# A change to a kernel

A Trainium2 kernel in Tile. Each change is traced through the code before it is run; then its result is given, and at the end why.

## The inputs

From the reference program:

~~~python
D_MODEL = 1024
BATCH = 1
SEQ = 512
DEPTH = 1
GRID_W = 64
HEAD_DIM = 64
N_Q_HEADS = 8
N_KV_HEADS = 2
GQA_GROUP = N_Q_HEADS // N_KV_HEADS
ATTN_W = N_Q_HEADS * HEAD_DIM
KV_W = N_KV_HEADS * HEAD_DIM
Q_BLOCK = 128
ROPE_THETA = 10000.0
SSD_HEAD_DIM = 64
SSD_HEADS = 8
SSD_W = SSD_HEADS * SSD_HEAD_DIM
SSD_GROUPS = 2
HEADS_PER_GROUP = SSD_HEADS // SSD_GROUPS
D_STATE = 64
D_CONV = 7
CONV_CH = SSD_W + 2 * SSD_GROUPS * D_STATE
CHUNK = 128
SPLIT_SIZES = (ATTN_W, KV_W, KV_W, SSD_W, CONV_CH, 2 * SSD_HEADS, 2 * D_MODEL)
IN_PROJ = sum(SPLIT_SIZES)
N_EXPERT_GROUPS = 4
EXPERTS_PER_GROUP = 4
N_EXPERTS = N_EXPERT_GROUPS * EXPERTS_PER_GROUP
TOP_K_IN_GROUP = 2
D_EXPERT = 512
EPS = 1e-6
kernel_name = "hybrid_gqa_ssd_hiermoe_block"
_drawn_inputs = setup_inputs
def setup_inputs(seed: int = 0) -> dict:
    key = jax.random.key(seed)
    ks = jax.random.split(key, 24)
    f32 = jnp.float32
    L = DEPTH
    def nrm(k, shape, fan_in):
        return jax.random.normal(k, shape, f32) * (fan_in ** -0.5)
    def gain(k, shape):
        return 1.0 + 0.02 * jax.random.normal(k, shape, f32)
    dt0 = jnp.exp(jax.random.uniform(ks[9], (L, 2, SSD_HEADS), f32, math.log(1e-3), math.log(1e-1)))
    dt_bias = dt0 + jnp.log(-jnp.expm1(-dt0))
    return {
        "x": jax.random.normal(ks[0], (BATCH, SEQ, D_MODEL), f32),
        "norm_mix_w": gain(ks[1], (L, D_MODEL)),
        "w_in": nrm(ks[2], (L, D_MODEL, IN_PROJ), D_MODEL),
        "b_gate": 0.02 * jax.random.normal(ks[3], (L, 2 * D_MODEL), f32),
        "q_norm_w": gain(ks[4], (L, HEAD_DIM)),
        "k_norm_w": gain(ks[5], (L, HEAD_DIM)),
        "w_attn_o": nrm(ks[6], (L, ATTN_W, D_MODEL), ATTN_W),
        "conv_w": nrm(ks[7], (L, D_CONV, CONV_CH), D_CONV),
        "conv_b": 0.02 * jax.random.normal(ks[8], (L, CONV_CH), f32),
        "dt_bias": dt_bias,
        "a_log": jnp.log(jax.random.uniform(ks[10], (L, 2, SSD_HEADS), f32, 1.0, 16.0)),
        "d_skip": 1.0 + 0.1 * jax.random.normal(ks[11], (L, SSD_HEADS), f32),
        "ssd_norm_w": gain(ks[12], (L, SSD_W)),
        "w_ssd_o": nrm(ks[13], (L, SSD_W, D_MODEL), SSD_W),
        "w_out": nrm(ks[14], (L, D_MODEL, D_MODEL), D_MODEL),
        "norm_ffn_w": gain(ks[15], (L, D_MODEL)),
        "w_router_group": nrm(ks[16], (L, D_MODEL, N_EXPERT_GROUPS), D_MODEL),
        "b_router_group": 0.01 * jax.random.normal(ks[17], (L, N_EXPERT_GROUPS), f32),
        "w_router_expert": nrm(ks[18], (L, D_MODEL, N_EXPERTS), D_MODEL),
        "b_router_expert": 0.01 * jax.random.normal(ks[19], (L, N_EXPERTS), f32),
        "w1": nrm(ks[20], (L, N_EXPERTS, D_MODEL, D_EXPERT), D_MODEL),
        "w3": nrm(ks[21], (L, N_EXPERTS, D_MODEL, D_EXPERT), D_MODEL),
        "w2": nrm(ks[22], (L, N_EXPERTS, D_EXPERT, D_MODEL), D_EXPERT),
    }
def setup_inputs(seed=0):
    import zlib
    import numpy as np
    out = dict(_drawn_inputs(seed))
    spreads = {}
    factors = {'b_gate': 4.849,
     'q_norm_w': 8.0,
     'k_norm_w': 8.0,
     'norm_ffn_w': 2.86,
     'b_router_group': 4.088,
     'b_router_expert': 8.0}
    for name, (base, spread) in spreads.items():
        noise = np.random.default_rng([zlib.crc32(name.encode()), seed]).standard_normal(out[name].shape)
        drawn = base * np.exp(spread * noise) if base else spread * noise
        out[name] = __import__('jax').numpy.asarray(drawn.astype(out[name].dtype))
    for name, factor in factors.items():
        out[name] = (out[name] * factor).astype(out[name].dtype)
    return out
~~~

## The kernel

This version passes the check below. Parts that the changes do not touch are left out, as marked.

~~~python
import math
from collections import deque
from contextlib import ExitStack
import numpy as np
import concourse.bass as bass
import concourse.tile as tile
from concourse import mybir
from concourse._compat import with_exitstack
F32 = mybir.dt.float32
F32R = mybir.dt.float32r
BF16 = mybir.dt.bfloat16
I32 = mybir.dt.int32
AF = mybir.ActivationFunctionType
ALU = mybir.AluOpType
AX = mybir.AxisListType
PSUM = bass.MemoryType.PSUM
P = 128
S = 512
D = 1024
NT = S // P
KD = D // P
NH = 8
HD = 64
# ... lines 24 to 26 left out
C_ID, C_IO, C_TOK, C_TC = 0, 128, 256, 260
C_TF, C_TB, C_TS = 268, 396, 524
# ... lines 29 to 46 left out
DLAT = 1.0
URGENT = -2000
SAME = {"dve": 0.13, "act": 0.06, "pool": 0.06}
PSB = {"mm": 2, "sc": 3, "tp": 2, "ac": 1}
CAP = 96
RN = 32
NR = CAP // RN
NQ = 4
# ... lines 55 to 60 stand in the diff
TABLE = 1.28
PL = -1486
PWO = -1166
PWE = 4323
# ... lines 65 to 69 left out
PGP = 1500
# ... lines 71 to 73 left out
def constants():
# ... lines 75 to 77 left out
    c[:, C_TF:C_TF + P] = p[:, None] <= p[None, :]
    c[:, C_TB:C_TB + P] = p[:, None] >= p[None, :]
    c[:, C_TS:C_TS + P] = p[:, None] < p[None, :]
    c[:, C_IO:C_IO + P] = p[None, :]
# ... lines 82 to 88 stand in the diff
    ang_r = (tok // 64).astype(np.float32)[:, None] * inv[None, :]
    ang_c = (tok % 64).astype(np.float32)[:, None] * inv[None, :]
    cos = np.concatenate([np.cos(ang_r)] * 2 + [np.cos(ang_c)] * 2, axis=1)
    sin = np.concatenate([-np.sin(ang_r), np.sin(ang_r), -np.sin(ang_c), np.sin(ang_c)], axis=1)
# ... lines 93 to 95 left out
class Late:
    def __init__(self, make, *a, **kw):
        self.make, self.tile = lambda: make(*a, **kw), None
# ... lines 99 to 102 left out
class Plan:
    def __init__(self, engines, pools):
        self.free, self.todo, self.tag, self.busy, self.table = dict(engines), [], None, {}, None
        self.pools = {k: [0.0] * n for k, n in pools.items()}
    def job(self, engine, us, emit, after=(), take=(), free=(), prio=0, lat=None, tab=None, duty=1.0):
        j = [engine, us, emit, list(after), list(take), list(free), prio, len(self.todo), None,
             LAT if lat is None else lat, self.tag, tab, duty]
        self.todo.append(j)
        return j
    def chain(self, engine, steps, after=(), take=(), free=(), prio=0):
        for i, (us, f, *e) in enumerate(steps):
            after = [self.job(e[0] if e else engine, us, f, after, take if i == 0 else (),
                              free if i == len(steps) - 1 else (), prio, tab=e[1] if len(e) > 1 else None)]
        return after[0]
    def release(self, j, names):
        j[5] += names
    def give(self, names, after):
        return self.job("any", 0.0, lambda: None, after, free=names, lat=0.0)
# ... lines 121 to 179 left out
def tile_block(ctx: ExitStack, tc: tile.TileContext, x, norm_mix_w, w_in, b_gate, q_norm_w, k_norm_w,
# ... lines 181 to 184 left out
    V, A, T, G = nc.vector, nc.scalar, nc.tensor, nc.gpsimd
    x, out = x[0], out[0]
    ctx.enter_context(tc.manual_schedule(engines={nc.sync.engine}))
    cp = ctx.enter_context(tc.tile_pool(name="cp", bufs=1))
    tiny = ctx.enter_context(tc.tile_pool(name="tiny", bufs=2))
    rawp = ctx.enter_context(tc.tile_pool(name="rawp", bufs=NB_RAW))
    whl = ctx.enter_context(tc.tile_pool(name="whl", bufs=NB_WHL))
    psp = ctx.enter_context(tc.tile_pool(name="psp", bufs=2, space=PSUM))
    h2_d = tc.dram_tile([S, D], F32, name="h2_d")
# ... lines 194 to 197 left out
    def pool(name, side=None):
        st = ExitStack()
        p = st.enter_context(tc.tile_pool(name=name, bufs=1, side=side, reuse_waits="tile"))
        return p, st
    def alloc(pl_, tag, kb, bufs):
        def f(nm, dt=F32, pat=None, **kw):
# ... lines 204 to 207 left out
    def rsqrt(y, v, n, eps=EPS):
        st = [(0.2, lambda: G.tensor_scalar(v, v, eps, None, op0=ALU.add), "pool")] if eps else []
        return st + [(0.3 + 0.165 * n, lambda: G.tensor_tensor(y, v, mhalf[:, 0:n], op=ALU.pow), "pool")]
    whl2, lp, wcount = [], [], [0]
# ... lines 212 to 226 left out
    ap1 = ctx.enter_context(tc.tile_pool(name="ap1", bufs=1, reuse_waits="tile"))
    a8 = alloc(ap1, "a8", 8, 4)
    qp, qp_x = pool("qp")
    a4 = alloc(qp, "a4", 4, NA4)
    def a2(nm, dt=F32, pat=None, **kw):
# ... lines 232 to 236 left out
    job = plan.job
# ... lines 238 to 240 left out
        if nm not in t_:
# ... lines 242 to 252 left out
    cst = cp.tile([P, C_TF], F32, name="cst")
# ... lines 254 to 293 left out
        j_ = job("pool", 1.03, lambda a=a, b=b, src=src: prm_load(a, b, src), prio=-800)
# ... lines 295 to 324 left out
    for i, nm in enumerate(LOADS.split()):
        kind, n = nm[0], int(nm[1:])
# ... lines 327 to 333 left out
        j_ = job("pe", 0.107, lambda: warm(1), [j_fv] + [j_] * (n > 0), ["ac"] * (n == 0), ["ac"] * (n == WARM - 1), prio=-50)
# ... lines 335 to 348 left out
        G.tensor_tensor(xts[t], xts[t], nmw, op=ALU.mult)
# ... lines 350 to 362 left out
    j_ = None
    for t in range(NT):
        o = PN[t]
        j_ = job("act", 1.04, lambda t=t: n_sq(t), [ld["x%d" % t]], prio=o)
        if t in POOLX:
            k_ = job("pool", 2.3, lambda t=t: n_w(t), [j_, ld["c3"]], prio=o + 1)
        j_ = plan.chain("dve", n_rs(t), [j_], prio=o)
# ... lines 370 to 385 left out
    def kv_lo(i):
        V.tensor_tensor(t_["kv", i][1], t_["kvr", i], t_["kv", i][0].bitcast(F32), op=ALU.subtract)
    def q_whi(i):
        w_ = [tl("qw%s%d" % (x_, i // 2), g8, F32R, K8, k=4) for x_ in "hl"]
        t_["qw", i] = [x_[:, i % 2 * 2:i % 2 * 2 + 2, :] for x_ in w_]
        A.activation(t_["qw", i][0], t_["qr", i], AF.Copy)
    def q_wlo(i):
        V.tensor_tensor(t_["qw", i][1], t_["qr", i], t_["qw", i][0].bitcast(F32), op=ALU.subtract)
# ... lines 394 to 404 left out
    def kv_lo_out(t):
        bk = t_["kvb", t]
        V.tensor_tensor(v_s[:, t, :, 64:128], bk[:, 128:256].rearrange("p (g d) -> p g d", g=2),
                        v_s[:, t, :, 0:64].bitcast(F32), op=ALU.subtract)
        V.tensor_tensor(dtr[:, t, :], bk[:, 256:272], prm[:, 0:16], op=ALU.add)
# ... lines 410 to 419 left out
        j_ = job("act", 0.77, lambda i=i: kv_hi(i), [ld["k%d" % i]], prio=PKV + i)
        j_w["k", i] = job("dve", 0.92, lambda i=i: kv_lo(i), [j_], free=["raw"], prio=PKV + i)
    for i in range(4):
        j_ = job("act", 0.95, lambda i=i: q_whi(i), [ld["q%d" % i]], prio=PQW + i)
# ... lines 424 to 427 left out
        j_ = None
# ... lines 429 to 432 left out
        k_ = job("act", 0.32, lambda t=t: kv_hi_out(t), [j_], prio=o)
        kvo = job("dve", 0.3, lambda t=t: kv_lo_out(t), [k_, j_prm[0]], free=["sc"], prio=o)
        done["dtr"] = done.get("dtr", []) + [kvo]
        j_ = None
# ... lines 437 to 447 left out
    def rope_w():
        wv_ = prm[:, 32:160].rearrange("p (j a b c) -> p j a b c", j=2, a=2, b=2)
        st = [(0.2, lambda: G.tensor_scalar(prm[:, 32:96], prm[:, 32:96], 1.0 / math.sqrt(HD), None, op0=ALU.mult))]
        st += [(0.2, lambda b=b: G.tensor_copy(wsw.rearrange("p j (a b c) -> p j a b c", a=2, b=2)[:, :, :, b, :],
                                               wv_[:, :, :, 1 - b, :])) for b in range(2)]
        for j in range(2):
            for src, b0, dst in ((prm[:, 32 + 64 * j:96 + 64 * j], 0, wc), (wsw[:, j, :], 256, ws)):
                st.append((0.65, lambda src=src, b0=b0, dst=dst, j=j: G.tensor_tensor(
                    dst[:, j], cs_t[:, b0:b0 + 256].rearrange("p (t d) -> p t d", t=NT),
                    src.unsqueeze(1).to_broadcast([P, NT, HD]), op=ALU.mult)))
        return st
# ... lines 459 to 461 left out
    def rows_t():
        t_["pst"] = bank("tp", "pst")
        T.transpose(t_["pst"][:, :P], rows, ident)
    def rows_out():
# ... lines 466 to 478 stand in the diff
    j_rope = plan.chain("pool", rope_w(), [j_prm[2], j_prm[3], ld["c0"]], prio=PR)
    j_ = job("dve", 0.3, skip_w, [ld["rows"], ld["c2"]], prio=-120)
    j_ = job("pe", 0.11, rows_t, [j_], ["tp"], prio=-120)
    j_pc = job("dve", 0.2, rows_out, [j_], free=["tp"], prio=-120)
# ... lines 483 to 488 left out
    def k_rs(t):
        return [(0.74, lambda: V.reduce_sum(ssq[:, t, :], t_["sq", t].rearrange("p (h d) -> p h d", d=HD), axis=AX.X))
# ... lines 491 to 508 left out
    def k_add(t):
        V.tensor_tensor(qkr[t], qkr[t], t_["rt", t], op=ALU.add)
# ... lines 511 to 513 left out
        j_ = job("act", 0.63, lambda t=t: k_sq(t), [raw_q[t]], ["qa"], prio=o)
        j_ = plan.chain("dve", k_rs(t), [j_], free=["qa"], prio=o)
        j_ = job("dve", 0.74, lambda t=t: k_mul(t), [j_], prio=o)
        j_ = job("dve", 0.94, lambda t=t: k_rot(t), [j_, j_rope], ["qa"], prio=o)
        j_ = job("dve", 0.8, lambda t=t: k_cos(t), [j_], prio=o)
        qk.append(job("dve", 0.74, lambda t=t: k_add(t), [j_], free=["qa"], prio=o))
    plan.give(["a2", "a2"], qk)
    xT, x_tok, St, Sa = [Late(a8, n, F32, K4, k=4) for n in ("xT", "x_tok", "St", "Sa")]
# ... lines 522 to 526 left out
    attT_h, attT_l, ssdT_h, ssdT_l = [Late(a8, n, F32R, K4, k=4) for n in ("attT_h", "attT_l", "ssdT_h", "ssdT_l")]
# ... lines 528 to 535 left out
    def weights(i):
        kind, m = chunks[i]
        def load():
            raw = t_["raw", i] = r4("wc_r%d" % i, F32, K8, k=KD)
            if kind == "m":
                nc.sync.dma_start(raw[:, 0:4, :], wo_v[:, :, m * P:(m + 1) * P])
                nc.sync.dma_start(raw[:, 4:8, :], wa_v[:, :, m * P:(m + 1) * P])
            else:
                nc.sync.dma_start(raw, w_in_v[:, :, base[kind] + m * P:base[kind] + (m + 1) * P])
# ... lines 545 to 547 left out
        def lo():
            h_, l_ = t_["w", i]
            V.tensor_tensor(l_, t_.pop(("raw", i)), h_.bitcast(F32), op=ALU.subtract)
        j_ = last["raw"] = job("dma", 1.46, load, [last["raw"]] if i else [], take=["raw"], prio=i, lat=DLAT)
        j_ = last["hi"] = job("act", 0.95, hi, [j_] + ([last["hi"]] if i else []), ["whl"], prio=PW[0] + i)
        lo_j[i] = job("dve", 1.14, lo, [j_], free=["raw"], prio=PW[1] + i)
    def stream(i):
        kind, m = chunks[i]
        for k in range(KD):
            def unit(k=k):
                if k == 0 or (kind == "m" and k == 4):
                    t_["b", i] = t_.get(("b", i), []) + [bank("mm", "b%d_%d" % (i, k))]
                wh, wl = t_["w", i]
                if kind == "m":
# ... lines 562 to 602 left out
        j_ = job("act", 1.14, head, [u, j_pc], ["a2"], ["mm"], prio=i)
        for qs in ((0, 1), (2, 4), (5, 6)):
            j_ = job("dve", 1.45, lambda qs=qs: taps(*qs), [j_], free=["a2"] if qs[1] == 6 else [], prio=i)
        j_ = done["silu"] = job("act", 0.52, silu, [j_], prio=i, tab="silu")
# ... lines 607 to 613 left out
    for i, (kind, m) in enumerate(chunks):
        weights(i)
    plan.tag = None
    def t64(nm, f=NT * 16):
# ... lines 618 to 634 left out
    def sp_log():
        u, r, s_, z_, pl = [lambda i=i: sf(i) for i in range(5)]
        st = [(0.1, lambda: V.tensor_scalar(r(), u(), 2.0, None, op0=ALU.add)),
# ... lines 638 to 664 left out
        V.tensor_tensor(wend, wend, dt, op=ALU.mult)
# ... lines 666 to 669 left out
        V.tensor_scalar(at_s, t_["pat"][:64, :P], -1.0, None, op0=ALU.mult)
    j_ = job("dve", 0.14, sp_abs, done["dtr"], ["a2"], prio=PD)
    j_ = job("act", 0.26, sp_exp, [j_, j_prm[1]], prio=PD, tab="exp")
    j_ = plan.chain("dve", sp_log(), [j_], free=["a2"], prio=PD)
    j_ = job("pe", 0.6, sp_sum, [j_, ld["c1"]], ["sc"], prio=PD)
# ... lines 675 to 677 left out
    j_ = job("pe", 0.11, sp_at, [j_an], ["sc"], prio=PD)
    j_ = job("dve", 0.2, sp_st, [j_], free=["sc"], prio=PD)
    j_ = job("pool", 1.03, lambda: G.dma_start(at_d, at_s), [j_], prio=0)
    done["at"] = job("any", 0.0, lambda: None, [j_], lat=2.3)
    def head_t(tiles, j, nm):
        pt = psp.tile([P, 512], F32R, tag="tp", name=nm, bufs=PSB["tp"])
# ... lines 684 to 687 left out
        k_ = t_["kd", t] = a2("kd%d" % t, F32R, "p (g j a d) -> p g j a d", g=2, j=2, a=2)
# ... lines 689 to 691 left out
        k_ = t_["kd", t]
# ... lines 693 to 702 left out
        j_ = job("act", 0.4, lambda t=t: key_hi(t), [qk[t]], ["a2"], prio=PK + t)
# ... lines 704 to 719 left out
    for i, (kind, m) in enumerate(chunks[:n_in]):
# ... lines 721 to 738 left out
    def state(c, g):
        st = t_["st", c, g] = bank("sc", "st%d_%d" % (c, g))
# ... lines 741 to 759 left out
        j_ = job("dve", 0.6, lambda c=c: state_in(c, 0), xd + [done["wend"]], ["a4"], prio=100 + c)
        j_ = job("dve", 0.6, lambda c=c: state_in(c, 1), [j_], prio=100 + c)
# ... lines 762 to 838 left out
            V.scalar_tensor_tensor(yT[:, m, cs], xT[:, m, cs], pc[:, m:m + 1], t_["py", c][:, m * P:(m + 1) * P],
                                   op0=ALU.mult, op1=ALU.add)
# ... lines 841 to 863 left out
        j_ = []
# ... lines 865 to 868 left out
        j_ = job("act", 0.293 * (8 - SEGV), lambda u=u_: ssd_seg(u, True), wait, ["a4"], [] if SEGV else ["ab"], prio=o)
# ... lines 870 to 872 left out
        j_ = job("act", 0.52, lambda u=u_: ssd_e2(u), [j_ld, j_se], prio=o, tab="exp")
        j_e = job("dve", 0.6, lambda u=u_: ssd_ec(u), [j_, done["cd"]], prio=o + 1)
        j_ = job("pe", 0.21, lambda u=u_: ssd_cb(u), [done["x", 5], done["x", 4], j_ab, ld["c1"]], ["sc"], prio=o)
        j_ = job("dve", 0.34, lambda u=u_: ssd_mask(u), [j_], ["cbm"], ["sc"], prio=o)
        j_ = done["mix"] = job("dve", 1.14, lambda u=u_: ssd_mix(u), [j_, j_se], free=["cbm"], prio=o)
# ... lines 878 to 880 left out
        j_ = job("pe", 1.6, lambda u=u_: ssd_out(u), [j_, j_e, j_x] + ca[0, c] + ca[1, c], ["tp"] if g == 0 else [],
                 ["eb", "a4"] + (["a2"] if g else []), prio=o)
# ... lines 883 to 906 left out
    j_ = job("act", 0.48, y_cp, yd, ["a2"], ["ac"], prio=150)
    j_ = job("pe", 0.43, y_tr, [j_], ["sc"], ["a2"], prio=150, duty=0.5)
    j_ = plan.chain("dve", y_norm(), [j_], free=["sc"], prio=150)
# ... lines 910 to 915 left out
        j_ = job("act", 0.61, lambda m=m: y_hi(m), [sd[m]], prio=PY)
# ... lines 917 to 943 left out
        nm = t_["nm", u] = tiny.tile([P, 1], F32, tag="nm", name="nm%d" % u, bufs=8)
# ... lines 945 to 996 left out
        j_ = job("pe", 0.22, lambda h=h: q_t(h), [qdj[i], qdj[i + 1]] + prev, ["tp"], ["a4", "a4"] if h % 4 == 3 else [],
                 prio=200 + 4 * h - 6)
# ... lines 999 to 1016 left out
        j_ = job("act", 0.48, lambda h=h: out_copy(h), [j_], ["a2"], prio=o)
        j_ = job("dve", 0.6, lambda h=h: out_add(h), [j_], ["a2"] if h % 2 == 0 else [], ["ac", "a2"], prio=o)
# ... lines 1019 to 1045 left out
        j_ = job("dve", 0.6, lambda m=m: m_add(m), [j_s, j_a], prio=500 + i)
        j_ = job("act", 0.52, lambda m=m: m_hi(m), [j_], prio=500 + i)
        done["m", m] = job("dve", 0.6, lambda m=m: m_lo(m), [j_], prio=500 + i)
    ebufs = deque()
# ... lines 1050 to 1062 left out
    j_ra = job("any", 0.0, room_a, [last["u"]], free=["whl"] * 2, lat=0.0)
# ... lines 1064 to 1099 left out
    j_nfc = job("dma", 0.3, lambda: nc.sync.dma_start(nfc, norm_ffn_w[0].rearrange("(p k) -> p k", k=KD)), [j_ra], prio=980,
                lat=DLAT)
# ... lines 1102 to 1112 left out
        j_ = last[take] = job("dma", 1.46, load, deps + [last[take]] if take in last else deps, [take], prio=prio, lat=DLAT)
        j_ = last["hi"] = job("act", 0.95, hi, [j_, last["hi"]], ["whl"], prio=sp)
# ... lines 1115 to 1167 left out
    def topk(t0, t1):
# ... lines 1169 to 1173 left out
        def beats(i):
            p_, b_ = pr()[:, s5], beat()[:, s5]
            pi_ = p_[:, :, i:i + 1].to_broadcast([P, n5, 3 - i])
# ... lines 1177 to 1184 left out
        st = [(0.08 + 0.02 * n, lambda: V.reduce_max(mx5()[:, s5], lv(), axis=AX.X)),
# ... lines 1186 to 1216 left out
    def oh_first(t):
        V.tensor_tensor(oh0()[:, t, :].rearrange("p (j i) -> p j i", j=4), iota[:, 0:RN].unsqueeze(1).to_broadcast([P, 4, RN]),
                        slot[:, t, :].rearrange("p (j q) -> p j q", q=NQ)[:, :, 0:1].to_broadcast([P, 4, RN]), op=ALU.is_equal)
# ... lines 1220 to 1232 left out
    def weigh():
# ... lines 1234 to 1237 left out
        def by_q(a):
            return a.rearrange("p t (j q) -> p t q j", q=NQ)
        def rcv(i):
            return rc[:, :, :, 2:18].rearrange("p t q (j i) -> p t q j i", i=4)[:, :, :, :, i]
        return [(0.14, lambda: V.tensor_tensor(cw, prv()[:, :, 4:20], mk, op=ALU.mult)),
                (0.10, lambda: V.reduce_max(gv(), prv()[:, :, 0:4], axis=AX.X)),
                (0.14, lambda: V.reduce_sum(wsum(), cw, axis=AX.X)),
# ... lines 1245 to 1248 left out
                (0.14, lambda: V.tensor_tensor(by_q(df()), by_q(cw), rcv(0), op=ALU.subtract)),
                (0.10, lambda: V.tensor_copy(rcv(1), by_q(df()))),
                (0.14, lambda: V.tensor_tensor(by_q(df()), by_q(df()), rcv(1), op=ALU.subtract)),
# ... lines 1252 to 1262 left out
    job("act", 0.09, lambda: A.activation(sqj()[:, 0:1], mhalf[:, 0:1], AF.Exp), [j_ra], prio=930, tab="exp")
    j_ = None
# ... lines 1265 to 1271 left out
    def after_add(t, nh, prio):
        j_ = job("dve", 0.6, lambda: x2_add(t, nh), j0[t] + [j_x2[t]], free=["mm" if nh or t < 2 else "sc"], prio=prio)
        s_ = job("act", 0.61, lambda: x2_sq(t, nh), [j_, j_ra], prio=prio + 1)
        k_ = job("pe", 0.43, lambda: u_t(t, nh), [j_], ["tp"], prio=prio, duty=0.5)
        k_ = job("act", 0.48, lambda: u_out(t, nh), [k_, j_ra], ["u"], ["tp"], prio=prio)
        k_ = job("pe", 0.29, lambda: logits(t, nh), [k_, j_wr] + jl[-1:] + (lgc[t - 2:t - 1] if nh and t > 1 else []), ["sc", "ac"] if not jl else [], ["u"], prio=prio)
# ... lines 1278 to 1283 left out
        w_ = job("act", 0.65, lambda: u_w(t, nh), [j_] + j_x2, prio=prio + (2 if t < NT - 1 or nh == 0 else 8))
        return j_, s_, k_, w_
    jl, js, j_lg, j_h2, j_st, lgc, lgd = [], {}, [], [], [], [], []
    for t in range(NT):
        js[t] = [after_add(t, 0, 600 + t)]
    j_top, j_slot, w1_, j_base = {}, {}, [[] for _ in range(4)], []
    for t in range(NT):
        o = PL + 10 * t
# ... lines 1292 to 1296 left out
        j_ = job("pool", 1.03, lambda t=t: x2_store(t), [js[t][1][0]], prio=o + 5)
        j_st.append(job("dma", 1.46, lambda: None, [j_], prio=-500, lat=DLAT))
        j_r = plan.chain("dve", u_rs(t), [js[t][0][1], js[t][1][1]], prio=o)
        j_lg.append(job("dve", 0.15, lambda t=t: lg_t(t), [j_r, js[t][1][2], j_wl], prio=o))
        j_ = job("pool", 1.03, lambda t=t: h2_store(t), [js[t][0][3], js[t][1][3]], prio=o + 1)
        j_h2.append(job("dma", 1.46, lambda: None, [j_], prio=-500, lat=DLAT))
        for t0, t1 in TG:
            if t1 == t + 1:
                j_ = plan.chain("dve", topk(t0, t1), j_lg[t0:t1] + [j_beat], prio=o)
                for t2 in range(t0, t1):
# ... lines 1307 to 1309 left out
                    j_slot[t2] = job("dve", 0.08, lambda t=t2: pos_b(t), [a_, k_], prio=o)
                    if t2 == NT - 2:
                        k_ = job("pe", 0.05, base_mm, [j_top[i] for i in range(NT - 1)] + [k_], prio=o + 2)
                        j_base.append(job("dve", 0.08, base_out, [k_], prio=o + 2))
    plan.give(["sc"], lgc)
    for kq in range(4):
# ... lines 1316 to 1322 stand in the diff
                               [j_, js[t][0][3], js[t][1][3]] + pgj[kb], ["sc"] if t == h == 0 else [], prio=PGP, duty=0.9)]
                pgt[t] += pgj[kb]
    j_ = plan.chain("dve", weigh(), [j_top[t] for t in range(NT)], prio=720)
    j_w5 = j_
    j_tab = job("act", 0.09, lambda: A.activation(sqj()[:, 0:1], mhalf[:, 0:1], AF.Silu), [j_top[NT - 1]], prio=0, tab="silu")
    j_ = job("pe", 0.1, counts, [j_top[t] for t in range(NT)], prio=800)
    job("dve", 0.1, lambda: V.scalar_tensor_tensor(cnt, low, -float(OFF), t_["plt"][:, 144:160], op0=ALU.add, op1=ALU.add),
        [j_, j_slot[NT - 1]], free=["ac"], prio=800)
# ... lines 1331 to 1333 left out
    ohp = [cp.tile([P, NT, P], BF16, name="oh_%d" % r) for r in range(NR)]
    TH = [Late(h8, "TH%d" % i, F32, "p (a k s) -> p a k s", a=2, k=KD) for i in range(NR)]
    GS = [Late(a8, "GS%d" % i, F32, "p (a n) -> p a n", a=2) for i in range(2)]
    YS = [Late(lambda nm, i=i: whl.tile([P, 1024], F32, tag=("hi", "lo")[i % 2], name=nm), "YS%d" % i) for i in range(4)]
    def T_(q, r):
        i = (q % 2) * NR + r
        return TH[i // 2][:, i % 2]
    GX = Late(h8, "GX", F32, "p (a n) -> p a n", a=2)
    def g_buf(r):
        return GS[0][:, r, :] if r < 2 else GX[:, 0, :]
# ... lines 1344 to 1347 left out
    def y_buf(r):
        return YS[r][:, :]
    def s_buf(r):
# ... lines 1351 to 1356 stand in the diff
        for t in YS:
            t[:, 0:512]
    def s_oh(q, r, t0=0, t1=NT):
        n = t1 - t0
        V.tensor_tensor(oh_(q, r)[:, t0:t1].rearrange("p t (j i) -> p t j i", j=4),
                        iota[:, r * RN:(r + 1) * RN].unsqueeze(1).unsqueeze(1).to_broadcast([P, n, 4, RN]),
                        slot[:, t0:t1].rearrange("p t (j q) -> p t j q", q=NQ)[:, :, :, q:q + 1].to_broadcast([P, n, 4, RN]),
                        op=ALU.is_equal)
    def s_mm(nm, q, rs, n):
        t_["pi", nm] = bank("tp", "pi" + nm)
        for r in rs:
            for t in range(NT):
                T.matmul(t_["pi", nm][:, r * NC_:r * NC_ + n], lhsT=oh_(q, r)[:, t, :], rhs=rc[:, t, q, 0:n], start=(t == 0),
                         stop=(t == NT - 1))
    def pi_(nm):
        return t_["pi", nm][:, 0:NC_ * NR].rearrange("p (r c) -> p r c", r=NR)
    def s_ix(nm, q, rs):
# ... lines 1374 to 1399 stand in the diff
        for j in range(4):
            T.transpose(pt[:, j * P:(j + 1) * P], src[:, g[3] * 4 + j, :], ident)
    def turned(g, on_v):
# ... lines 1403 to 1431 left out
    def spent(x_, q, kk):
        for j in range(4):
            t_.pop(("raw", x_, q, kk, j))
            ebufs.append(t_.pop(("buf", x_, q, kk, j), r4))
    def by_k(a):
        return a.rearrange("n (p k) -> n k p", k=4)
    def g_silu(q, r):
        A.activation(s_buf(r).rearrange("n (k p) -> n k p", k=4), by_k(t_["p", "u", q, r]), AF.Silu, scale=ri[q][:, r:r + 1])
    def g_mul(q, r):
# ... lines 1441 to 1447 stand in the diff
        nc.sync.dma_start(t_[("raw",) + key], src)
    def source(x_, e, kk):
        if x_ in "uv":
            return (w1v if x_ == "u" else w3v)[e][:, kk * 2:kk * 2 + 2, :]
        return w2v[e][:, kk:kk + 1, :].rearrange("p k (a n) -> p (k a) n", a=2)
    def more(make, nm, after):
        t = Late(make, nm, F32, "p (a n) -> p a n", a=2)
        job("any", 0.0, lambda: ebufs.extend(halves(t)), after, free=["e"] * 2, lat=0.0)
    wo_all = [j for t in range(NT) for j in j0[t]] + [j for kq in range(4) for j in w1_[kq]]
    j_rooms = job("any", 0.0, rooms, wo_all, lat=0.0)
    uts = [js[t][n][i] for t in range(NT) for n in range(2) for i in (2, 3)]
# ... lines 1459 to 1466 stand in the diff
    at = {ph: 2000 + 100 * i for i, ph in enumerate(phases)}
    jw, jT, jti, jri, jtu, jpi, jsT, jy, jmul, jgx, jm, jg_ = {}, {}, {}, {}, {}, {}, {}, {}, {}, {}, {}, []
    for x_, q in phases:
        for kk in range(4):
            for j in range(4):
                key = (x_, q, kk, j)
# ... lines 1473 to 1480 stand in the diff
                       prio=o - 4 + (0 if r else 19)) for t0, n in ((0, NT - 1), (NT - 1, 1))] for r in rs]
        else:
            oh = [[job("dve", 0.6, lambda r=r: s_oh(q, r), [j_slot[t] for t in range(NT)] + [j_rooms] * (q % 2) + (jti.get(q - 2, [])[:1]),
                       prio=o)] for r in rs]
        if q == 0:
            k_ = job("pe", 0.4, lambda: s_mm("a", q, rs[1:], 2), oh[1] + oh[2], ["tp"], prio=o, duty=0.1)
            jx = job("dve", 0.2, lambda: s_ix("a", q, rs[1:]), [k_], free=["tp"], prio=o)
        nm = "q%d" % q
        k_ = jpi[q] = job("pe", 0.5, lambda: s_mm(nm, q, rs, NC_), sum(oh, []) + [j_w5] + ([jx] if q == 0 else []), ["tp"], prio=o + 5 * (q == 0), duty=0.1)
        j_ = k_
        if q:
            jx = j_ = job("dve", 0.2, lambda: s_ix(nm, q, rs), [k_], prio=o)
        tis = []
        def step(i):
# ... lines 1495 to 1506 stand in the diff
    def turn_jobs(prio, tags, groups):
        dep, take, free = [], list(tags), []
        for x_, q, r, kb in groups:
            if x_ == "t":
                dep.append(jgx[q, r])
                take += ["T"] * (kb == 0)
                free += ["G"] * kb
# ... lines 1514 to 1516 left out
        k_ = jtu[groups[0]] = job("pe", 0.44 * len(groups) + 0.2, lambda: [turn(g, tag) for g, tag in zip(groups, tags)], dep, take, free, prio=prio, duty=0.5)
# ... lines 1518 to 1529 left out
    for kb in range(2):
        jT[0, 0, kb] = job("act" if kb else "dve", 1.0 if kb else 0.7, lambda kb=kb: first_out(kb), pgj[kb] + [j_rooms, j_nfc],
                           ["T"] * (kb == 0), ["sc"], prio=400)
    def up_jobs(x_, q, prev, rs=tuple(range(NR))):
        o, tags = at[x_, q] + 30 * (q == 0 and rs[0] > 0), ("sc", "sc", "sc") if x_ == "v" else ("mm", "mm", "ac")
        nk = KD
        order_ = [(r, k) for k in range(nk) for r in rs]
        if (x_, q) == ("v", NQ - 1):
            order_.sort(key=lambda o_: o_ if o_[1] >= nk - 2 else (-1, o_[1]))
        for n, (r, k) in enumerate(order_):
            dep = [jw[x_, q, k // 2, j] for j in range(4)] + [jT[q, r, k // 4]] + prev
            end = (r, k % 2) == (NR - 1, 1)
# ... lines 1542 to 1547 left out
            if k == nk - 1:
                p_ = o - 1500
                if x_ == "u":
                    jmul[q, r] = job("act", 0.6, lambda r=r: g_silu(q, r), prev + [j_top[NT - 1], jri[q, 0]], ["s"], [tags[r]], prio=p_, tab="silu")
# ... lines 1552 to 1554 left out
    def y_jobs(q, r, h, k, tag, o, prev):
        end = (r, h) == (NR - 1, "1")
# ... lines 1557 to 1562 left out
        if k == 3:
# ... lines 1564 to 1566 left out
            if hi:
                k_ = job("pool", 1.03, lambda: scatter(q, r), [jy[q, r, 0], jy[q, r, 1]] + jsc[-1:], prio=o)
                jsc.append(job("dma", 1.3, lambda: None, [k_], free=["ys"], prio=-400, lat=6.0))
        return prev
    def y_ev(h, q, r, hi):
        o, i, w_ = y_buf(r)[:, hi * 512:(hi + 1) * 512], t_["p", h, q, r], ti[q][:, r:r + 1]
        if hi:
            V.tensor_scalar(o, i, w_, None, op0=ALU.mult)
        else:
            A.activation(o, i, AF.Copy, scale=w_)
    for q in range(NQ):
        sl_jobs(q)
    u_, v_ = [[at[x_, q] for q in range(NQ)] for x_ in "uv"]
    prev, jsc = [], []
# ... lines 1581 to 1587 stand in the diff
    turn_jobs(v_[0] + 34, ("tp", "tp", "mm", "mm"), tg(1, 0) + tg(1, 1))
    turn_jobs(v_[0] + 40, ("tp", "tp", "mm"), tg(1, 2) + sg_(0, 0))
    for x_, q in phases[2:]:
        if x_ == "u":
            prev = up_jobs(x_, q, prev)
            s_ = sg_(q - 1, 0, 1, 2)[q == 1:]
            if q < NQ - 1:
                turn_jobs(u_[q] + 6, ("tp", "tp", "sc", "sc", "sc")[q == 1:], s_ + tg(q + 1, 0))
                turn_jobs(u_[q] + 14, ("tp", "tp", "sc", "sc"), tg(q + 1, 1) + tg(q + 1, 2))
            else:
                turn_jobs(u_[q] + 6, ("tp", "tp", "sc"), s_)
        elif x_ == "v":
            prev = up_jobs(x_, q, prev)
            for r in range(NR) if q == NQ - 1 else ():
                turn_jobs(v_[q], ("tp",), sg_(q, r))
        else:
            ks = [(k, h, r) for k in range(4) for h in "01" for r in range(NR)]
            tags = (("sc", "mm"), ("sc", "mm"), ("sc", "ac"))
            if q == NQ - 1:
                ks.sort(key=lambda o_: o_[2])
                tags = (("mm", "mm"), ("ac", "sc"), ("sc", "sc"))
            for n, (k, h, r) in enumerate(ks):
                prev = y_jobs(q, r, h, k, tags[r][int(h)], at[x_, q] + n, prev)
    plan.run()
    order.close()
    nxi = cp.tile([P, NE + 1], I32, name="nxi")
    nxf = cp.tile([P, NE + 1], F32, name="nxf")
    V.tensor_scalar(nxf[:, 0:NE], cnt, CAP + 0.5, None, op0=ALU.is_gt)
    for th in [CAP * i + 0.5 for i in (2, 3, 4, 5)]:
        V.scalar_tensor_tensor(nxf[:, 0:NE], cnt, th, nxf[:, 0:NE], op0=ALU.is_gt, op1=ALU.add)
    V.reduce_sum(nxf[:, NE:NE + 1], nxf[:, 0:NE], axis=AX.X)
    V.tensor_copy(nxi, nxf)
    tab = cp.tile([P, NE, 2 * NT], F32, name="tab")
    V.tensor_copy(tab[:, :, 0:NT], slot.rearrange("p t e -> p e t"))
    V.tensor_copy(tab[:, :, NT:], cw.rearrange("p t e -> p e t"))
    nc.scalar.dma_start(tab_d.rearrange("e p j -> p e j"), tab)
    cur = cp.tile([P, 2 * NT], F32, name="cur")
    rcx = cp.tile([P, NT, 8], BF16, name="rcx")
# ... lines 1626 to 1632 stand in the diff
    def xround(e):
        V.tensor_scalar(cur[:, 0:NT], cur[:, 0:NT], -float(CAP), None, op0=ALU.add)
        V.tensor_tensor(ohx, iota[:, :N].unsqueeze(1).to_broadcast([P, NT, N]),
                        cur[:, 0:NT].unsqueeze(2).to_broadcast([P, NT, N]), op=ALU.is_equal)
# ... lines 1637 to 1649 stand in the diff
            pt = bank("tp", "ptx%d" % k0)
            for j in range(4):
                T.transpose(pt[:, j * P:j * P + N], src[:N, k0 + j, :], ident[:N, :N])
            return pt.rearrange(K4, k=4)[:, :, :N]
        for k0 in (0, 4):
            V.tensor_tensor(tx[:, k0:k0 + 4, :N], turn(g.rearrange("n (k p) -> n k p", k=KD), k0),
                            nfc[:, k0:k0 + 4].unsqueeze(2).to_broadcast([P, 4, N]), op=ALU.mult)
        ex = [w[bass.ds(e, 1)].rearrange("o p k f -> p (o k) f") for w in (w1v, w3v, w2v)]
# ... lines 1658 to 1661 left out
        def product(w_, lh, nk, cols, tag, nm):
            b_ = bank(tag, nm)
            for kk in range(nk // 2):
                raw = xpiece("%s_%d" % (nm, kk), w_[:, kk * 2:kk * 2 + 2, cols])
                for k in range(2):
                    T.matmul(b_[:N, :], lhsT=lh[:, kk * 2 + k, :N], rhs=raw[:, k, :], start=kk + k == 0,
                             stop=(kk + 1) * 2 == nk and k == 1)
            return b_
        sk = s_[:N].rearrange("n (k p) -> n k p", k=4)
        A.activation(sk, by_k(product(ex[0], tx, KD, slice(0, DE), "mm", "pux")[:N]), AF.Silu, scale=fxx[:N, 3:4])
        V.scalar_tensor_tensor(sk, by_k(product(ex[1], tx, KD, slice(0, DE), "mm", "pvx")[:N]), fxx[:N, 3:4], sk,
                               op0=ALU.mult, op1=ALU.mult)
        A.activation(sT[:, :, :N], turn(s_.rearrange("n (k p) -> n k p", k=4), 0), AF.Copy)
# ... lines 1675 to 1681 stand in the diff
            with tc.If(nx_e > 0):
                nc.sync.dma_start(cur, tab_d[bass.ds(e, 1)].rearrange("o p j -> p (o j)"))
                V.tensor_copy(rcx[:, :, 0:2], rc[:, :, 0, 0:2])
                V.tensor_copy(rcx[:, :, 5:8], rc[:, :, 0, 18:21])
                V.tensor_copy(rcx[:, :, 2], cur[:, NT:])
                V.tensor_tensor(dfx, cur[:, NT:], rcx[:, :, 2], op=ALU.subtract)
                V.tensor_copy(rcx[:, :, 3], dfx)
                V.tensor_tensor(dfx, dfx, rcx[:, :, 3], op=ALU.subtract)
# ... lines 1690 to 1695 left out
def kernel(**inputs):
    import concourse.bacc as bacc
    from concourse.bass_utils import run_bass_kernel_spmd
    nc = bacc.Bacc("TRN2", target_bir_lowering=False, num_devices=1)
    arrays, args = {}, []
    vals = {n: np.ascontiguousarray(inputs[n]) for n in _INS}
    vals["consts"] = constants()
# ... lines 1703 to 1710 stand in the diff
~~~

## The check

Each version is built for the chip and then run in the instruction-level simulator with its race detector on. The run must end, and the outputs must be finite and agree with the reference within bounds. A version can fail by a data race, a semaphore race, a deadlock, NaN or inf, wrong values, a read of memory that it has not written, or a refusal by the build. The simulator fills memory that was never written with NaN and refuses most reads of bytes that still belong to an earlier tile. Tile gives a tile its slot at its first write; tiles of one tag take their slots in the order in which the code first writes them, while other ready work may be reordered; a deadlock over slots is found when the kernel is built.

## Change 1, to the kernel above

~~~diff
--- before.py
+++ after.py
@@ -55,6 +55,7 @@
 NC_ = 21
 LATG = 5.0
 OFF = 2048
+NONE = 4096
 TG = ((0, 2), (2, 3), (3, 4))
 WARM = 36
 TICK = 10.24 / 3
@@ -82,7 +83,7 @@
     for t in range(NT):
         c[:, C_TOK + t] = t * P + p
         c[:, C_TC + 2 * t] = p
-        c[:, C_TC + 2 * t + 1] = t * P
+        c[:, C_TC + 2 * t + 1] = t * P - NONE
     tok = np.arange(S)
     half = HD // 2
     inv = (np.float32(10000.0) ** (-np.arange(0, half, 2, dtype=np.float32) / np.float32(half))).astype(np.float32)
@@ -466,13 +467,11 @@
         V.tensor_copy(pc, t_["pst"][:, :R_N])
     rc = cp.tile([P, NT, NQ, NC_], BF16, name="rc")
     msk = cp.tile([P, 4], F32, name="msk")
-    spare = cp.tile([P, 1], F32, name="spare")
     tsb = cp.tile([P, P], BF16, name="tsb")
     def router_c():
         V.tensor_copy(rc[:, :, :, 0:2],
                       cst[:, C_TC:C_TC + 8].rearrange("p (t j) -> p t j", j=2).unsqueeze(2).to_broadcast([P, NT, NQ, 2]))
         V.reduce_sum(msk, ident.rearrange("p (j i) -> p j i", j=4), axis=AX.X)
-        V.tensor_scalar(spare, cst[:, C_TOK:C_TOK + 1], float(S), None, op0=ALU.add)
         V.tensor_copy(tsb, tris)
         V.reduce_sum(sel, ident.rearrange("p (q c) -> p c q", q=4)[:, 0:20, :], axis=AX.X)
     aexp = qp.tile([P, 16], F32, tag="aexp", name="aexp")
@@ -1316,7 +1315,7 @@
         plan.give(["whl"], w1_[kq])
     pgj, pgt = {0: [], 1: []}, [[], [], []]
     for t in range(NT - 1):
-        j_ = job("dve", 0.17, lambda t=t: oh_first(t), [j_slot[t]], prio=PGP)
+        j_ = job("dve", 0.17, lambda t=t: oh_first(t), [j_slot[t]], prio=-1000)
         for kb in range(2):
             for h in range(2):
                 pgj[kb] = [job("pe", 0.29 + 0.22 * (t == h == 0), lambda t=t, kb=kb, h=h: pg_first(t, kb, (2 * h, 2 * h + 1)),
@@ -1351,6 +1350,8 @@
         return (YS[3][:, 0:512], YS[3][:, 512:1024], GS[1][:, 0, 0:512])[r]
     def sT_(r):
         return (GS[1][:, 0, 512:1024], GS[1][:, 1, 0:512], GS[1][:, 1, 512:1024])[r].rearrange(K4, k=4)
+    def clear(r):
+        G.memset(g_buf(r), 0.0)
     def rooms():
         for t in TH + GS + [GX]:
             t[:, 0]
@@ -1374,26 +1375,24 @@
         if q not in ix:
             ix[q] = tiny.tile([P, NR], I32, tag="ix", name="ix%d" % q, bufs=NQ)
         a, b = rs[0], rs[-1] + 1
-        V.tensor_scalar(ix[q][:, a:b], pi_(nm)[:, a:b, 0], 0.0, None, op0=ALU.add)
+        V.tensor_scalar(ix[q][:, a:b], pi_(nm)[:, a:b, 0], float(NONE), None, op0=ALU.add)
         V.tensor_tensor(ix[q][:, a:b], ix[q][:, a:b], pi_(nm)[:, a:b, 1], op=ALU.add)
-    ix, ti, sx, ri = {}, {}, {}, {}
+    ix, ti, ri = {}, {}, {}
     def s_ti(nm, q):
         tiny_ = lambda n, sh, dt=F32, bufs=2: tiny.tile([P] + sh, dt, tag=n, name="%s%d" % (n, q), bufs=bufs)
         w_, own = tiny_("w_", [NR, 4, 4]), tiny_("own", [NR, 4])
-        ti[q], sx[q], fx = tiny_("ti", [NR], F32, NQ), tiny_("sx", [NR], I32, NQ), tiny_("fx", [NR])
+        ti[q] = tiny_("ti", [NR], F32, NQ)
         ri[q] = tiny_("ri", [NR], F32, NQ)
         st = [lambda: V.reduce_sum(ri[q], pi_(nm)[:, :, 18:21], axis=AX.X)]
         st += [lambda r=r: V.tensor_tensor(w_[:, r], pi_(nm)[:, r, 2:18].rearrange("p (j i) -> p j i", i=4),
                                           msk.unsqueeze(2).to_broadcast([P, 4, 4]), op=ALU.mult) for r in range(NR)]
-        st += [lambda: V.tensor_copy(fx, pi_(nm)[:, :, 0]),
-               lambda: V.tensor_tensor(fx, fx, pi_(nm)[:, :, 1], op=ALU.add),
-               lambda: V.reduce_sum(own, w_.rearrange("p r j i -> p r i j"), axis=AX.X),
-               lambda: V.reduce_sum(ti[q], own[:, :, 0:3], axis=AX.X),
-               lambda: V.scalar_tensor_tensor(fx, fx, spare[:, 0:1], own[:, :, 3], op0=ALU.subtract, op1=ALU.mult),
-               lambda: V.tensor_scalar(sx[q], fx, spare[:, 0:1], None, op0=ALU.add)]
+        st += [lambda: V.reduce_sum(own, w_.rearrange("p r j i -> p r i j"), axis=AX.X),
+               lambda: V.reduce_sum(ti[q], own[:, :, 0:3], axis=AX.X)]
+        if q == 0:
+            st.append(lambda: s_ix(nm, q, [0]))
         return [(0.09, f) for f in st]
     def gather(g, i):
-        G.indirect_dma_start(g, None, h2_d, bass.IndirectOffsetOnAxis(ap=i, axis=0))
+        G.indirect_dma_start(g, None, h2_d, bass.IndirectOffsetOnAxis(ap=i, axis=0), bounds_check=S - 1, oob_is_err=False)
     def turn(g, tag):
         pt = t_["pt", g] = bank(tag, "pt%s%d_%d" % (g[0], g[1], g[2] * 2 + g[3]))
         src = g_buf(g[2]).rearrange("n (k p) -> n k p", k=KD) if g[0] == "t" else s_buf(g[2]).rearrange("n (k p) -> n k p", k=4)
@@ -1441,7 +1440,8 @@
         s_ = s_buf(r).rearrange("n (k p) -> n k p", k=4)
         V.scalar_tensor_tensor(s_, by_k(t_["p", "v", q, r]), ri[q][:, r:r + 1], s_, op0=ALU.mult, op1=ALU.mult)
     def scatter(q, r):
-        G.indirect_dma_start(out, bass.IndirectOffsetOnAxis(ap=sx[q][:, r:r + 1], axis=0), y_buf(r), None, compute_op=ALU.add)
+        G.indirect_dma_start(out, bass.IndirectOffsetOnAxis(ap=ix[q][:, r:r + 1], axis=0), y_buf(r), None, bounds_check=S - 1,
+                             oob_is_err=False, compute_op=ALU.add)
     def eload(key, src):
         t_[("buf",) + key] = ebufs.popleft()
         t_[("raw",) + key] = t_[("buf",) + key]("%s%d_%d_%d" % key, F32, K8, k=2)
@@ -1459,8 +1459,9 @@
     pgs = pgj[0] + pgj[1]
     for i in range(2):
         more(g8, "EXx%d" % i, [j for t in (2 * i, 2 * i + 1) for n in range(2) for j in js[t][n]] + j_st[2 * i:2 * i + 2])
-    more(a8, "EXr0", uts + [j_rooms])
-    more(a8, "EXr1", uts + pgs + [j_w5, j_tab, j_rooms])
+    for i, h, after in ((0, 1, [j_ra]), (0, 0, uts), (1, 0, uts + pgs + [j_w5, j_tab]), (1, 1, uts + pgs + [j_w5, j_tab])):
+        job("any", 0.0, lambda i=i, h=h: ebufs.append(
+            lambda nm, dt=F32, pat=None, **kw: lp[i][:, h * 1024:(h + 1) * 1024].rearrange(pat, **kw)), after, free=["e"], lat=0.0)
     for i in range(2):
         more(g8, "EXu%d" % i, j_h2[2 * i:2 * i + 2] + (pgt[0] + pgt[1], pgt[2])[i])
     phases = [("u", 0), ("v", 0), ("u", 1), ("w", 0), ("v", 1), ("u", 2), ("w", 1), ("v", 2), ("u", 3), ("w", 2), ("v", 3), ("w", 3)]
@@ -1473,8 +1474,9 @@
                 jw[key] = last["e"] = job(
                     "dma", 1.29, lambda key=key: eload(key, source(key[0], 4 * key[3] + key[1], key[2])),
                     [j_rq] + ([last["e"]] if "e" in last else []), ["e"], prio=1000 + len(jw), lat=DLAT)
+    jcl = [job("pool", 0.9, lambda r=r: clear(r), [j_rooms], prio=PL + 40 + r) for r in (1, 2, 0)]
     def sl_jobs(q):
-        o = (700, at["u", 0] + 8, at["v", 0] + 38, at["v", 0] + 39)[q]
+        o = (700, at["u", 0] + 32, at["v", 0] + 38, at["v", 0] + 39)[q]
         rs = list(range(NR))
         if q == 0:
             oh = [[job("dve", 0.17 * n, lambda r=r, t0=t0, n=n: s_oh(q, r, t0, t0 + n), [j_slot[t] for t in range(t0, t0 + n)],
@@ -1495,12 +1497,12 @@
             if not tis:
                 tis.extend(s_ti(nm, q))
             tis[i][1]()
-        for i in range(NR + 7):
-            j_ = jri[q, i] = job("dve", 0.09, lambda i=i: step(i), [j_], free=["tp"] if i == NR + 6 else [], prio=o + 6 * (q == 0))
+        for i in range(NR + 3 + (q == 0)):
+            j_ = jri[q, i] = job("dve", 0.09, lambda i=i: step(i), [j_], free=["tp"] if i == NR + 2 + (q == 0) else [], prio=o + 6 * (q == 0))
         jti[q] = [k_, j_]
         for r in rs:
             if (q, r) != (0, 0):
-                k_ = job("pool", 1.03, lambda r=r: gather(g_buf(r), ix[q][:, r:r + 1]), [jx, j_rooms] + j_h2 + jg_[-1:],
+                k_ = job("pool", 1.03, lambda r=r: gather(g_buf(r), ix[q][:, r:r + 1]), [jx, j_rooms] + j_h2 + jcl + jg_[-1:],
                          ["G"], prio=o + r)
                 jg_.append(k_)
                 jgx[q, r] = job("dma", 1.3, lambda: None, [k_], prio=-500, lat=LATG)
@@ -1581,7 +1583,7 @@
     for x_ in "uv":
         prev = up_jobs(x_, 0, prev, (0,))
     turn_jobs(v_[0] + 6, ("tp", "tp", "sc", "sc"), [("t", 0, r, kb) for kb in range(2) for r in (1, 2)])
-    for q in (2, 3):
+    for q in (1, 2, 3):
         jpi[q][3].append(jtu["t", 0, 1, 0])
     for x_ in "uv":
         prev = up_jobs(x_, 0, prev, (1, 2))
@@ -1626,7 +1628,6 @@
     dfx = cp.tile([P, NT], F32, name="dfx")
     ohx = ohp[0][:, :, 0:CAP]
     ixx = cp.tile([P, 1], I32, name="ixx")
-    sxx = cp.tile([P, 1], I32, name="sxx")
     fxx = cp.tile([P, 4], F32, name="fxx")
     tot = nc.values_load(nxi[0:1, NE:NE + 1], min_val=0, max_val=80)
     N = CAP
@@ -1637,13 +1638,9 @@
         pi = bank("ac", "pix")
         for t in range(NT):
             T.matmul(pi[:N, 0:8], lhsT=ohx[:, t, :], rhs=rcx[:, t, :], start=(t == 0), stop=(t == NT - 1))
-        V.tensor_scalar(ixx[:N], pi[:N, 0:1], pi[:N, 1:2], None, op0=ALU.add)
-        V.tensor_scalar(fxx[:N, 0:1], pi[:N, 0:1], pi[:N, 1:2], spare[:N, 0:1], op0=ALU.add, op1=ALU.subtract)
+        V.tensor_scalar(ixx[:N], pi[:N, 0:1], pi[:N, 1:2], float(NONE), op0=ALU.add, op1=ALU.add)
         V.reduce_sum(fxx[:N, 1:2], pi[:N, 2:5], axis=AX.X)
         V.reduce_sum(fxx[:N, 3:4], pi[:N, 5:8], axis=AX.X)
-        V.tensor_scalar(fxx[:N, 2:3], fxx[:N, 1:2], 0.0, None, op0=ALU.is_gt)
-        V.tensor_tensor(fxx[:N, 0:1], fxx[:N, 0:1], fxx[:N, 2:3], op=ALU.mult)
-        V.tensor_scalar(sxx[:N], fxx[:N, 0:1], spare[:N, 0:1], None, op0=ALU.add)
         g, tx, s_, sT, y_ = g_buf(0), T_(0, 0), s_buf(0), sT_(0), y_buf(0)
         gather(g[:N], ixx[:N, 0:1])
         def turn(src, k0):
@@ -1675,7 +1672,8 @@
         for h in range(2):
             hs = slice(h * 512, (h + 1) * 512)
             A.activation(y_[:N, hs], product(ex[2], sT, 4, hs, "sc", "pyx%d" % h)[:N], AF.Copy, scale=fxx[:N, 1:2])
-        G.indirect_dma_start(out, bass.IndirectOffsetOnAxis(ap=sxx[:N, 0:1], axis=0), y_[:N], None, compute_op=ALU.add)
+        G.indirect_dma_start(out, bass.IndirectOffsetOnAxis(ap=ixx[:N, 0:1], axis=0), y_[:N], None, bounds_check=S - 1,
+                             oob_is_err=False, compute_op=ALU.add)
     with tc.If(tot > 0):
         with tc.For_i(0, NE) as e:
             nx_e = nc.values_load(nxi[0:1, bass.ds(e, 1)], min_val=0, max_val=5)
@@ -1703,8 +1701,8 @@
     for name, a in vals.items():
         arrays["in_%s_dram" % name] = a
         args.append(nc.dram_tensor("in_%s_dram" % name, a.shape, mybir.dt.from_np(a.dtype), kind="ExternalInput").ap())
-    args.append(nc.dram_tensor("out_0_dram", (1, S + P, D), F32, kind="ExternalOutput").ap())
+    args.append(nc.dram_tensor("out_0_dram", (1, S, D), F32, kind="ExternalOutput").ap())
     with tile.TileContext(nc) as tc:
         tile_block(tc, *args)
     r = run_bass_kernel_spmd(nc, [arrays], core_ids=[0])
-    return r.results[0]["out_0_dram"][:, :S]
+    return r.results[0]["out_0_dram"]
~~~

### Trace

1. The hunks in order.
   - `NONE = 4096` is new, and column `C_TC + 2t + 1` becomes `t * P - NONE`.
   - `spare` and its write go.
   - `oh_first` moves from priority `PGP` to -1000.
   - `clear(r)` is new: a GpSimd memset of `g_buf(r)`.
   - `s_ix` adds 4096. `s_ti` loses `fx` and `sx`, and for q=0 gains an `s_ix` over column 0.
   - `gather` and `scatter` get `bounds_check=S - 1, oob_is_err=False`, and `scatter` indexes with `ix`.
   - The `EXr0`/`EXr1` tiles of `a8` become four half views of `lp[0]` and `lp[1]`.
   - `jcl` holds three memset jobs that every gather waits on. `sl_jobs` changes its q=1 priority and its step count.
   - `jpi[1]` gets a wait on `jtu["t", 0, 1, 0]`.
   - The overflow round drops `sxx` and uses `ixx` for both DMAs.
   - The output shrinks from 640 rows to 512.

2. Does the shifted base survive `rc`, which is BF16? The values are -4096, -3968, -3840 and -3712, that is -32, -31, -30 and -29 times 128, each within eight significant bits. Column 0 holds 0..127, also exact. A one-hot matmul picks one row, so PSUM holds p and t*128-4096, or 0 and 0 for an empty slot. `s_ix` stores p+4096 in I32, then adds column 1. Token 0 gives 0, token 300 (t=2, p=44) gives 4140-3840=300, and token 511 gives 4223-3712=511. An empty slot gives 4096. All are far below 2^24, the limit of exactness that the Trainium skill's VectorE page gives for integer operands. The indices are right.

3. Does every column of `ix[0]` get written? `s_ix("a", 0, rs[1:])` writes columns 1 and 2, as before. Column 0 used to be needed by nobody, since (0,0) is not gathered, but `scatter(0, 0)` now reads it. `s_ti` appends `s_ix(nm, q, [0])`; there a=0, b=1, and `pi_("q0")[:, 0:1]` was filled by `s_mm(nm, q, rs, NC_)` over all three r. For q>0, `s_ix(nm, q, rs)` writes all three. `tiny` has `bufs=NQ` for tag `ix`, so the four stay distinct.

4. Do the step count and the bank release agree? The list is 1 (`ri`) + 3 (`w_`) + 2 (`own`, `ti`) = 6 = NR+3, or 7 for q=0. The loop is `range(NR + 3 + (q == 0))`, and `free=["tp"]` falls on i=5, or i=6 for q=0. The bank is given back after its last reader, the new `s_ix`. Printed readers name only `jri[q, 0]` and `jti[q]`. The dependency lines of `y_jobs` are left out. Since `ti` is read by `y_ev` before `scatter`, an emission of `scatter(0, 0)` ahead of step 6 would need the gap to fall between the last two steps of a 0.09 us chain, with the whole w product squeezed in; w of q=0 starts at priority 2300 against 706 for the chain.

5. Can a skipped row bring NaN? Index 4096 exceeds 511, so the gather leaves that row of `g_buf` alone. Those are `GS[0][:, 0]`, `GS[0][:, 1]` and `GX[:, 0]`, each [P, 1024]. `G.memset(g_buf(r), 0.0)` covers all 128 partitions of all three, in SBUF, which GpSimd may write. Each gather has `+ jcl`, so all three memsets are emitted first. For q=1..3 a skipped row holds an earlier token, which is finite. The transpose moves rows of the source into columns; afterwards a stale column affects only its own output row. `ri` is 0 there, as the one-hot sum is empty, so silu gives 0 and `g_mul` multiplies by 0. `scatter` skips the row. No stale value reaches `out`.

6. Does the skip change what is added? The old code sent a row to `spare` where `own[:, :, 3]` was 0; an unused slot has exactly that and index 4096. The Trainium skill's DMA page warns that a repeated destination index in one scatter keeps one addend. Within one DMA the rows are experts 4j+q, one per group, and a token's two experts lie in one group, so real indices stay unique; 4096 repeats but writes nothing. Scatters remain chained by `jsc[-1:]`.

7. Could `clear` stall over slots? `GS[0]` and `GX` are now first written by the memset. `jcl` waits on `j_rooms`, which waits on `wo_all`. Priority around -1446 puts these writes early on the GpSimd queue, ahead of later `h2_store` work, but their own requirement is the end of the output projection, already emitted. GS takes two of the four `a8` slots; `EXr0` and `EXr1` no longer ask for any. The h8 slot count is left out, but GX and the three TH tiles were wanted there before.

8. Are the `lp` halves free when weights land in them? `eload` calls the lambda with `K8, k=2`, and 1024 floats split into 2 by 512, matching `source`. `spent` puts the same callable back, so reuse works. Tokens are 4 × 1 "e" as against 2 × 2. `lp[0]` low half waits on `uts`; `lp[1]` waits on `uts + pgs + [j_w5, j_tab]`, the same lists as for the old tiles, and `j_w5` follows every `topk`. Dropping `j_rooms` fits, since no new slot is taken. The half `lp[0]`, h=1, waits only on `j_ra`; whether anything lives there stands in lines left out, so this remains the open point. A load emitted over live data would give wrong values, but no printed line places any there.

9. Does the added wait on `jpi[1]` close a cycle? `turn_jobs` keys `jtu` by `groups[0]`, here ("t",0,1,0), so the name exists. That turn needs `jgx[0,1]` and `jgx[0,2]`, whose gathers come first in `jg_` and need only the q=0 index, `jcl` and h2. Tokens "G" for q=0 number two. Nothing in that path waits on `jpi[1]`. Its priority becomes 2032, against 2106 for the turn, but the added dependence orders them. No cycle. `oh_first` at -1000 still waits on `j_slot[t]`, so only its place moves.

10. Overflow round: `tensor_scalar` takes PSUM data, a PSUM [P,1] pointer scalar and an immediate; the Trainium skill's PSUM page excludes pointer scalars from the one-PSUM-input limit. p + (t*128-4096) + 4096 is the token; an empty slot is 4096. `fxx` columns 0 and 2 lose both writers and readers. `g[:96]` was cleared and later gathered into, hence finite; `fxx` column 3 is 0 on empty rows.

11. Output of 512 rows: real indices stop at 511, and nothing printed addresses row 512 or above now that `spare` is gone.

12. Weighing: indices, initialisation, bank release and the new wait all close. The riskiest new access is the weight load into `lp[0]`, h=1, after `j_ra`, where any former tenant is not printed; next are the skipped gather rows, closed by `clear` and `+ jcl`. No printed line shows a fault, so a pass is forecast, with wrong values as the main remaining risk.

Verdict before the run: it passes the check (chance of passing: 75 in 100).

### Result

The version passed the check. It also gave the right result on a Trainium2 chip.

## Why change 1 passed

A near version read memory that it had not written, or went out of bounds:

~~~text
RuntimeError: Attempt to read data for sbuf tensor ix0_3820 (id: 478) accessed memory that's uninitialized
~~~

From that version to this one:

~~~diff
--- before.py
+++ after.py
@@ -1389,4 +1389,6 @@
         st += [lambda: V.reduce_sum(own, w_.rearrange("p r j i -> p r i j"), axis=AX.X),
                lambda: V.reduce_sum(ti[q], own[:, :, 0:3], axis=AX.X)]
+        if q == 0:
+            st.append(lambda: s_ix(nm, q, [0]))
         return [(0.09, f) for f in st]
     def gather(g, i):
@@ -1458,6 +1460,7 @@
     for i in range(2):
         more(g8, "EXx%d" % i, [j for t in (2 * i, 2 * i + 1) for n in range(2) for j in js[t][n]] + j_st[2 * i:2 * i + 2])
-    more(a8, "EXr0", uts + [j_rooms])
-    more(a8, "EXr1", uts + pgs + [j_w5, j_tab, j_rooms])
+    for i, h, after in ((0, 1, [j_ra]), (0, 0, uts), (1, 0, uts + pgs + [j_w5, j_tab]), (1, 1, uts + pgs + [j_w5, j_tab])):
+        job("any", 0.0, lambda i=i, h=h: ebufs.append(
+            lambda nm, dt=F32, pat=None, **kw: lp[i][:, h * 1024:(h + 1) * 1024].rearrange(pat, **kw)), after, free=["e"], lat=0.0)
     for i in range(2):
         more(g8, "EXu%d" % i, j_h2[2 * i:2 * i + 2] + (pgt[0] + pgt[1], pgt[2])[i])
@@ -1474,5 +1477,5 @@
     jcl = [job("pool", 0.9, lambda r=r: clear(r), [j_rooms], prio=PL + 40 + r) for r in (1, 2, 0)]
     def sl_jobs(q):
-        o = (700, at["v", 0] + 32, at["v", 0] + 38, at["v", 0] + 39)[q]
+        o = (700, at["u", 0] + 32, at["v", 0] + 38, at["v", 0] + 39)[q]
         rs = list(range(NR))
         if q == 0:
@@ -1495,6 +1498,6 @@
                 tis.extend(s_ti(nm, q))
             tis[i][1]()
-        for i in range(NR + 3):
-            j_ = jri[q, i] = job("dve", 0.09, lambda i=i: step(i), [j_], free=["tp"] if i == NR + 2 else [], prio=o + 6 * (q == 0))
+        for i in range(NR + 3 + (q == 0)):
+            j_ = jri[q, i] = job("dve", 0.09, lambda i=i: step(i), [j_], free=["tp"] if i == NR + 2 + (q == 0) else [], prio=o + 6 * (q == 0))
         jti[q] = [k_, j_]
         for r in rs:
~~~

The fragile place is column 0 of `ix[0]`. Before the change nothing read it: the gather is guarded by `if (q, r) != (0, 0):`, `s_ix("a", 0, rs[1:])` writes columns 1 and 2 only, and `scatter(0, 0)` took `sx[0]`. Now `scatter` reads `ix[q][:, r:r + 1]`, so (0, 0) needs that column.

For q=0 the new `st.append(lambda: s_ix(nm, q, [0]))` fills it from the `q0` bank. The loop `range(NR + 3 + (q == 0))` runs it as the seventh step, and `free=["tp"]` moves to i=6, behind it.

The near version had neither line. It stopped on uninitialized bytes of `ix0_3820`. The message does not name the reader; `scatter(0, 0)` is the likely one, since no other printed line reads column 0 of `ix[0]`. The deciding rule, that memory must be written before it is read, comes from the message; which column lacked a writer comes from the code.

The skipped rows hold too: an empty slot gives 4096, above `S - 1`. `clear(r)` fills all three gather buffers, every gather waits on `jcl`, and zero `ri` makes the row's product zero. The passing run on the chip agrees.

The trace in hindsight. The forecast was right. Step 3 decided it and names the near version's fault: column 0, `scatter(0, 0)`, and the appended `s_ix`.

Step 5 is false in "For q=1..3 a skipped row holds an earlier token": (0, 0) is never gathered, so a skipped row of (1, 0) holds the zeros of `clear(0)`.

Step 7 gives a wrong reason in "ahead of later `h2_store` work": `h2_store` has priorities -1485, -1475, -1465 and -1455, the clears -1446 to -1444, and `URGENT = -2000` suggests smaller goes first, so priority alone does not put the clears ahead. A clear may still precede a store whose inputs are not ready; the order that was emitted is not printed.

Step 4 rested on the unprinted dependencies of `y_jobs`, step 7 on the unprinted h8 slot count, and step 8 on whether `lp[0]`, h=1, has an unprinted tenant. The passing build and run settle these for this schedule.

To carry over. When an index tile takes over another's job, list every column the new reader uses, the cases the old reader skipped included, and find the write for each. When that write reads a PSUM bank, check that the bank's release moves behind it.
